# A change to a kernel

A Trainium2 kernel in raw Bass. Each change is traced through the code before it is run; then its result is given, and at the end why.

## The inputs

From the reference program:

~~~python
D_MODEL = 1024
BATCH = 1
SEQ = 256
DEPTH = 2
MIX_WIDTH = D_MODEL // 4
HEAD_DIM = 64
N_BRANCH = 4
A_WIDTH = MIX_WIDTH
A_GROUPS = A_WIDTH // HEAD_DIM
A_GROUP_DIM = A_WIDTH // A_GROUPS
A_CHUNK = 128
B_HEADS = MIX_WIDTH // HEAD_DIM
B_HEAD_DIM = HEAD_DIM
B_ROT_DIM = B_HEAD_DIM // 4
MOBA_BLOCK = 256
MOBA_TOPK = 3
MOBA_QBLK = 32
C_WIDTH = MIX_WIDTH
CONV_WIDTH = 3
D_HEADS = MIX_WIDTH // HEAD_DIM
D_NOPE = 64
D_ROPE = 32
D_V = 64
D_Q_LORA = 192
D_KV_LORA = 128
MLA_QBLK = 128
D_FF = 4 * D_MODEL
ROPE_THETA = 500000.0
NORM_EPS = 1e-6
SPLIT_SIZES = (A_WIDTH, A_WIDTH,
               B_HEADS * B_HEAD_DIM, B_HEADS * B_HEAD_DIM, B_HEADS * B_HEAD_DIM,
               C_WIDTH, C_WIDTH, C_WIDTH,
               D_Q_LORA, D_KV_LORA, D_ROPE,
               N_BRANCH * D_MODEL)
IN_COLS = (2 * A_WIDTH + 3 * B_HEADS * B_HEAD_DIM + 3 * C_WIDTH
           + D_Q_LORA + D_KV_LORA + D_ROPE + N_BRANCH * D_MODEL)
F32 = jnp.float32
def setup_inputs(seed: int = 0) -> dict:
    key = jax.random.key(seed)
    ks = jax.random.split(key, 20)
    L = DEPTH
    def nrm(k, shape, fan_in):
        return jax.random.normal(k, shape, F32) * (fan_in ** -0.5)
    def gain(k, shape):
        return 1.0 + 0.05 * jax.random.normal(k, shape, F32)
    return {
        'x': jax.random.normal(ks[0], (BATCH, SEQ, D_MODEL), F32),
        'g_pre_mix': gain(ks[1], (L, D_MODEL)),
        'w_in': nrm(ks[2], (L, D_MODEL, IN_COLS), D_MODEL),
        'a_ln_g': gain(ks[3], (L, A_WIDTH)),
        'a_ln_b': 0.02 * jax.random.normal(ks[4], (L, A_WIDTH), F32),
        'a_w_s': nrm(ks[5], (L, A_GROUPS, A_CHUNK, A_CHUNK), A_CHUNK),
        'a_b_s': gain(ks[6], (L, A_GROUPS, A_CHUNK)),
        'c_w_conv': nrm(ks[7], (L, CONV_WIDTH, C_WIDTH), CONV_WIDTH),
        'd_q_norm_g': gain(ks[8], (L, D_Q_LORA)),
        'd_w_uq': nrm(ks[9], (L, D_Q_LORA, D_HEADS, D_NOPE + D_ROPE), D_Q_LORA),
        'd_kv_norm_g': gain(ks[10], (L, D_KV_LORA)),
        'd_w_ukv': nrm(ks[11], (L, D_KV_LORA, D_HEADS, D_NOPE + D_V), D_KV_LORA),
        'w_branch': nrm(ks[12], (L, N_BRANCH, MIX_WIDTH, D_MODEL), MIX_WIDTH),
        'w_out': nrm(ks[13], (L, D_MODEL, D_MODEL), D_MODEL),
        'g_post_mix': gain(ks[14], (L, D_MODEL)),
        'g_pre_mlp': gain(ks[15], (L, D_MODEL)),
        'w_mlp_in': nrm(ks[16], (L, D_MODEL, D_FF), D_MODEL),
        'w_mlp_out': nrm(ks[17], (L, D_FF, D_MODEL), D_FF),
        'g_post_mlp': gain(ks[18], (L, D_MODEL)),
    }
def setup_inputs(seed=0):
    import zlib
    import numpy as np
    out = dict(_drawn_inputs(seed))
    spreads = {}
    factors = {'a_ln_g': 3.367, 'a_ln_b': 8.0, 'd_q_norm_g': 8.0, 'd_kv_norm_g': 4.335, 'a_b_s': 2.882}
    for name, (base, spread) in spreads.items():
        noise = np.random.default_rng([zlib.crc32(name.encode()), seed]).standard_normal(out[name].shape)
        drawn = base * np.exp(spread * noise) if base else spread * noise
        out[name] = __import__('jax').numpy.asarray(drawn.astype(out[name].dtype))
    for name, factor in factors.items():
        out[name] = (out[name] * factor).astype(out[name].dtype)
    return out
~~~

## The kernel

This version passes the check below. Parts that the changes do not touch are left out, as marked.

~~~python
from contextlib import ExitStack
import concourse.bass as bass
from concourse import mybir
F32 = mybir.dt.float32
F32R = mybir.dt.float32r
ALU = mybir.AluOpType
ACT = mybir.ActivationFunctionType
P = 128
NORM_EPS = 1e-6
LN_EPS = 1e-5
GELU_CUBE = 0.044715
GELU_SCALE = 0.7978845608028654
# ... lines 13 to 16 left out
def hybrid_trunk(nc: bass.Bass, x_in: bass.AP, g_pre_mix: bass.AP, w_in: bass.AP, a_ln_g: bass.AP,
# ... lines 18 to 22 left out
    L, D, _ = w_in.shape
    S = x_in.shape[1]
    T = S // P
    KT = D // P
    MIX = w_branch.shape[2]
    FT = MIX // P
    NB = w_branch.shape[1]
    HEADS, HD = MIX // 64, 64
    FF = w_mlp_in.shape[2]
    A_GROUPS = a_w_s.shape[1]
    D_IN = Q_LORA + KV_LORA + D_ROPE
    QK = D_NOPE + D_ROPE
    assert (T, KT, FT, NB, HEADS, A_GROUPS) == (2, 8, 2, 4, 4, 4)
    COL_AV, COL_C, COL_D = MIX, 5 * MIX, 8 * MIX
    COL_GATE = COL_D + D_IN
    CHUNK = 2048
    FFC = CHUNK // KT
    STEPS = FF // FFC
    C_D, C_FEAT, C_GATE, C_BRANCH, C_OUT, C_MLP = 4, 8, 12, 28, 32, 36
    CHUNKS = C_MLP + 2 * STEPS
    C_IN2, C_LOOP = C_MLP + 2, C_MLP + 4
# ... lines 44 to 50 stand in the diff
            return ctx.enter_context(nc.sbuf_tensor(name, shape, dt))[:]
        def sem(name):
            return ctx.enter_context(nc.semaphore(name))
        psum = ctx.enter_context(nc.psum_tensor("banks", [P, 8, 512], F32))[:]
        raw = sb("raw", [P, RAW, CHUNK // 2])
        w_hi = sb("w_hi", [P, RING, CHUNK], F32R)
        w_lo = sb("w_lo", [P, RING, CHUNK], F32R)
        x = sb("x", [P, T, D])
        xT_both = sb("xT_both", [P, KT, 2, S], F32R)
        xT_hi = xT_both[:, :, 0, :]
        xT_lo = xT_both[:, :, 1, :]
        brT_hi = sb("brT_hi", [P, NB * FT, S], F32R)
        brT_lo = sb("brT_lo", [P, NB * FT, S], F32R)
# ... lines 64 to 76 left out
        gate_th = sb("gate_th", [P, NB * 2 * KT * P])
        gate_v = gate_th.rearrange("p (i j n) -> p i j n", i=NB, j=4)
        th1 = gate_th[:, 2048:4096]
        th2 = gate_th[:, 4096:6144]
        th3 = gate_th[:, 6144:8192]
# ... lines 82 to 86 left out
        ln_g = th2[:, 1024:1280]
        ln_b = th2[:, 1280:1536]
        u2 = th2[:, 1536:2048]
        z = th3[:, 0:FT * (S + 2)].rearrange("p (f n) -> p f n", f=FT)
# ... lines 91 to 96 stand in the diff
        qTB = sb("qTB", [P, FT, S])
        kTB = sb("kTB", [P, FT, S])
        qTD = sb("qTD", [P, HEADS, S])
        kTD = sb("kTD", [P, HEADS, S])
# ... lines 101 to 105 left out
        vec_rows = sb("vec_rows", [9, P])
# ... lines 107 to 124 left out
        row_sum = sb("row_sum", [P, 2, T, HEADS])
        inv_sum = sb("inv_sum", [P, 2, T, HEADS])
        start_mark = sb("start_mark", [P, 3])
# ... lines 128 to 133 stand in the diff
        chunk_used = sem("chunk_used")
        x_landed = [sem(f"x_landed{i}") for i in range(2 * T)]
        tables_landed = sem("tables_landed")
# ... lines 137 to 143 left out
        side_landed = sem("side_landed")
        consts_ready = sem("consts_ready")
# ... lines 146 to 217 left out
        merged_ready = sem("merged_ready")
# ... lines 219 to 245 left out
        assert len(UNITS) == 16
# ... lines 247 to 251 left out
        PAIRS = STEPS // 2 - 2
# ... lines 253 to 258 left out
        def shape_of(c):
# ... lines 260 to 263 left out
            if c < C_BRANCH:
                return KT, 256
            if c < C_MLP:
                return 2, D
            return (KT, FFC) if c < C_IN2 or (c % 2 == 0 and c < CHUNKS - 3) else (2, D)
        def size_of(c):
            k, n = shape_of(c)
            return k * n
        def halves(c):
# ... lines 273 to 278 stand in the diff
        def both(c):
            return view(w_hi, c), view(w_lo, c)
        def nth(l, per_layer, i):
            return l * per_layer + i + 1
        def used(l, c):
            return nth(l, CHUNKS, c) + RING
        def split_done(l, c, i=0):
            return nth(l, HALVES, part_of(c, halves(c) - 1) + 8 * i) + 2 * RING
        def row_half(k, t, h):
            return 4 * k + 2 * t + h
        def hidden_slot(k):
            return 4 if k == STEPS - 1 else 2 * (k % 2)
        def columns(h):
            return slice(h * (D // 2), (h + 1) * (D // 2))
# ... lines 293 to 295 left out
        @block.sync
        def _(sp):
            def load(l, c, src, i=0):
                k, n = shape_of(c)
# ... lines 300 to 310 stand in the diff
                if l > 0:
                    sp.dma_start(gain_pre, g_pre_mix[l].partition_broadcast(P)).then_inc(gain_pre_landed, 16)
                for c in range(C_D):
# ... lines 314 to 320 stand in the diff
                    (vec_rows[0:6, :], c_w_conv[l].rearrange("k (f p) -> (k f) p", p=P)),
                    (vec_rows[6:7, :], d_q_norm_g[l, 0:P].unsqueeze(0)),
                    (vec_rows[7:8, 0:Q_LORA - P], d_q_norm_g[l, P:Q_LORA].unsqueeze(0)),
                    (vec_rows[8:9, :], d_kv_norm_g[l].unsqueeze(0)),
# ... lines 325 to 328 left out
                    (w_uq[0:Q_LORA - P, 1, :], d_w_uq[l, P:Q_LORA].rearrange("r h e -> r (h e)")),
                    (w_ukv, d_w_ukv[l].rearrange("r h e -> r (h e)")),
                ]
                for g in range(A_GROUPS):
                    half = 64 * (g % 2)
                    side.append((bias_s[half:half + 64, g // 2, :], a_b_s[l, g].partition_broadcast(64)))
                for dst, src in side:
                    sp.dma_start(dst, src).then_inc(side_landed, 16)
                for c in range(C_D, C_FEAT):
                    k0 = 2 * (c - C_D)
                    load(l, c, w_in_v[l, :, k0:k0 + 2, COL_D:COL_D + D_IN])
                for c in range(C_FEAT, C_GATE):
                    col = COL_C + 256 * (c - C_FEAT) if c < C_GATE - 1 else 0
                    load(l, c, w_in_v[l, :, :, col:col + 256])
                sp.wait_ge(xn_ready, nth(l, 8, row_half(0, 1, 1)))
                sp.dma_start(gain_pre, g_pre_mlp[l].partition_broadcast(P)).then_inc(gain_pre_landed, 16)
                sp.dma_start(gain_post, g_post_mix[l].partition_broadcast(P)).then_inc(gain_post_landed, 16)
# ... lines 346 to 355 left out
                load(l, C_IN2, mlp_in_v[l, 2])
                load(l, C_LOOP - 1, mlp_out_v[l, 0])
                with sp.Fori(0, PAIRS) as i:
# ... lines 359 to 362 left out
                load(l, CHUNKS - 4, mlp_in_v[l, STEPS - 1])
                for k in range(STEPS - 3, STEPS):
                    load(l, CHUNKS - STEPS + k, mlp_out_v[l, k])
                sp.wait_ge(y_scaled, nth(l, 8, row_half(0, 1, 1)))
                sp.dma_start(gain_post, g_post_mlp[l].partition_broadcast(P)).then_inc(gain_post_landed, 16)
            for t in range(T):
                for h in range(2):
                    sp.wait_ge(x_updated, 8 + nth(L - 1, 8, row_half(1, t, h)))
                    sp.dma_start(out_v[t, :, columns(h)], x[:, t, columns(h)]).then_inc(stored, 16)
            sp.wait_ge(stored, 2 * 16 * T)
        @block.scalar
# ... lines 374 to 384 stand in the diff
            def x_squares(l, k, t):
                for h in range(2):
                    if k == 0:
# ... lines 388 to 393 left out
            def y_square(l, k, t, h):
                if t == T - 1 and h == 1:
                    act.wait_ge(chunk_used, used(l, (C_MLP if k == 0 else CHUNKS) - 1))
# ... lines 397 to 401 left out
            def xT_evacuate(l, k, t, blocks=range(2)):
                for b in blocks:
                    act.wait_ge(xT_psum, nth(l, 8, row_half(k, t, b)))
                    nc.scalar.copy(xT_hi[:, 4 * b:4 * b + 4, t * P:(t + 1) * P],
                                   psum[:, 4 + 2 * t + b, :].rearrange("p (k n) -> p k n", k=4)
                                   ).then_inc(xT_hi_ready, 1)
            def gate_tanh(l, g, t):
                if t == 0:
                    act.wait_ge(gate_psum, nth(l, 8, g))
                else:
                    act.wait_ge(chunk_used, used(l, C_GATE + 2 * g + 1))
                nc.scalar.activation(gate_v[:, g // 2, 2 * t + g % 2, :], psum[:, 6 + t, :], ACT.Tanh,
                                     scale=0.5).then_inc(gate_ready, 1)
            def merged_hi(l, t):
                for b in range(2):
                    act.wait_ge(mergedT_psum, nth(l, 4, 2 * t + b))
                    nc.scalar.activation(xT_hi[:, 4 * b:4 * b + 4, t * P:(t + 1) * P],
# ... lines 419 to 426 left out
            def head_copy(l, h):
                act.wait_ge(probsT_psum, nth(l, 8, h))
                nc.scalar.copy(probsT[:, h % 2, :], psum[:, 2, 0:3 * P]).then_inc(probsT_copied, 1)
            def branch_hi(l, i, src):
                nc.scalar.copy(brT_hi[:, FT * i:FT * i + FT, :].rearrange("p f n -> p (f n)"), src
                               ).then_inc(brT_hi_ready, 1)
            def side_step(l, s):
                if C_GATE < s <= C_BRANCH and (s - C_GATE) % 2 == 0:
                    gate_tanh(l, (s - C_GATE) // 2 - 1, 0)
                if s == 4:
                    act.wait_ge(vec_psum, nth(l, 1, 0))
                    nc.scalar.copy(vec_cols, psum[:, 6, 0:9]).then_inc(vec_copied, 1)
                    act.wait_ge(wsT_psum, nth(l, 1, 0))
                    nc.scalar.copy(w_sT.rearrange("p g t -> p (g t)"), psum[:, 7, :]).then_inc(wsT_copied, 1)
                    act.wait_ge(proj_copied, nth(l, 4, 3))
                    nc.scalar.activation(av_tmp, proj[:, :, 0:MIX], ACT.Square).then_inc(av_squared, 1)
                if s == 6:
                    act.wait_ge(av_inner, nth(l, 1, 0))
                    nc.scalar.activation(av_tmp, av_tmp, ACT.Tanh, scale=GELU_SCALE).then_inc(av_tanh, 1)
                    for n, dst in enumerate((qTB, kTB)):
                        act.wait_ge(qkTB_psum, nth(l, 2, n))
                        nc.scalar.copy(dst.rearrange("p f n -> p (f n)"), psum[:, 6 + n, :]).then_inc(qkTB_copied, 1)
                if s == 8:
                    act.wait_ge(chunk_used, used(l, C_FEAT - 1))
                    for t in range(T):
                        nc.scalar.copy(d_in[:, t, :], psum[:, 4 + t, 0:D_IN]).then_inc(d_in_copied, 1)
# ... lines 453 to 457 left out
                if s == 10:
                    act.wait_ge(d_latentT_psum, nth(l, 1, 0))
                    act.wait_ge(vec_copied, nth(l, 1, 0))
                    nc.scalar.activation(cqT[:, 0, :], psum[:, 4, 0:S], ACT.Copy, scale=vec_cols[:, 6:7])
                    nc.scalar.activation(ckvT, psum[:, 4, S:2 * S], ACT.Copy, scale=vec_cols[:, 8:9])
# ... lines 463 to 475 left out
                if s == 12:
                    act.wait_ge(chunk_used, used(l, C_GATE - 1))
# ... lines 478 to 481 left out
                if s in (13, 14):
                    for n in range(2):
                        j = 2 * (s - 13) + n
                        act.wait_ge(qkTD_psum, nth(l, 4, j))
                        dst = (qTD, kTD)[j // 2][0:QK, 2 * (j % 2):2 * (j % 2) + 2, :]
# ... lines 487 to 504 left out
            def proj_copy(l, g, t):
                if t == 0:
                    act.wait_ge(proj0_psum, nth(l, 2, g))
                else:
                    act.wait_ge(chunk_used, used(l, 2 * g + 1))
                nc.scalar.copy(proj[:, t, 512 * g:512 * g + 512], psum[:, 2 * t + g, :]).then_inc(proj_copied, 1)
            nc.scalar.dma_start(gain_rows, g_pre_mix[0].rearrange("(k p) -> k p", p=P)).then_inc(gain_rows_landed, 16)
            x_squares(0, 0, 0)
            for l in range(L):
# ... lines 514 to 567 left out
                split_half(l, C_IN2, 0)
                x_squares(l, 1, 1)
                split_half(l, C_IN2, 1)
                def hidden_copy(t):
                    if t == 0:
                        act.wait_ge(hidden0_psum, nth(l, 1, 0))
                    else:
                        act.wait_ge(chunk_used, used(l, C_MLP + 1))
                    nc.scalar.copy(hidden_rows[:, t, 0:2 * FFC], psum[:, 2 * t, :]).then_inc(hidden_copied, 1)
                hidden_copy(0)
                xT_evacuate(l, 1, 1)
                split(l, C_IN2 + 1)
                split(l, C_LOOP)
                hidden_copy(1)
                def hidden_hi(k):
# ... lines 583 to 585 left out
                    act.wait_ge(relu_ready, nth(l, STEPS, k))
                    nc.scalar.activation(brT_hi[:, 2 * k:2 * k + 2, :].rearrange("p f n -> p (f n)"),
                                         hidden_relu[:, k, :], ACT.Square).then_inc(hidden_hi_ready, 1)
                def hidden_copy_part(k, i=0):
                    act.wait_ge(chunk_used, used(l, C_MLP + 2 * k - (2 if k == STEPS - 1 else 1) + 4 * i))
                    act.wait_ge(relu_ready, nth(l, STEPS, k - 1 + 2 * i))
                    bank = 4 + 2 * (k % 2)
                    nc.scalar.copy(hidden_part.rearrange("p (f n) -> p f n", f=2), psum[:, bank:bank + 2, S:2 * S]
                                   ).then_inc(part_copied, 1)
                def hidden_round(k, i=0):
                    act.wait_ge(hidden_squared, nth(l, STEPS, k + 2 * i))
                    nc.scalar.copy(brT_hi[:, hidden_slot(k):hidden_slot(k) + 2, :].rearrange("p f n -> p (f n)"),
# ... lines 598 to 609 left out
                split(l, CHUNKS - 2)
                hidden_copy_part(STEPS - 2)
                hidden_round(STEPS - 2)
                split(l, CHUNKS - 1)
                hidden_copy_part(STEPS - 1)
                hidden_round(STEPS - 1)
# ... lines 616 to 627 left out
        def _(dve):
            v = nc.vector
            def split_half(l, c, h, i=0):
                q = part_of(c, h)
# ... lines 632 to 638 stand in the diff
                    split_half(l, c, h, i)
            def normalise(l, k, t):
                if (l, k) != (0, 0):
                    dve.wait_ge(gain_pre_landed, 16 * (2 * l + k))
# ... lines 643 to 647 left out
            def xT_evacuate(l, k, t, blocks=range(2)):
                for b in blocks:
                    dve.wait_ge(xT_hi_ready, nth(l, 8, row_half(k, t, b)))
                    cut = slice(t * P, (t + 1) * P)
                    v.tensor_tensor(xT_lo[:, 4 * b:4 * b + 4, cut],
                                    psum[:, 4 + 2 * t + b, :].rearrange("p (k n) -> p k n", k=4),
                                    xT_hi[:, 4 * b:4 * b + 4, cut].bitcast(F32), ALU.subtract
                                    ).then_inc(xT_lo_ready, 1)
            def normalise_first():
                dve.wait_ge(gain_cols_psum, 1)
                v.tensor_copy(gain_cols, psum[:, 2, 0:KT]).then_inc(gain_cols_ready, 1)
# ... lines 659 to 696 left out
            def head_mask(l, h):
                scale = -(float(HD) ** -0.5 if h < 4 else float(QK) ** -0.5)
                dve.wait_ge(scores_psum, nth(l, 8, h))
                bank = psum[:, h % 2, :]
                apart(dve)
                v.tensor_tensor_reduce(probs[:, h % 2, 0:P], bank[:, 0:P], causal[:, P:2 * P], scale, 3.0e38,
                                       ALU.add, ALU.min, neg_max[:, h % 2, 0:1]).then_inc(scores_masked, 1)
                v.tensor_tensor_reduce(probs[:, h % 2, P:3 * P], bank[:, P:3 * P], causal, scale, 3.0e38,
# ... lines 705 to 714 left out
            def branch_lo(l, i, order, src):
# ... lines 716 to 720 left out
            def side_step(l, s):
# ... lines 722 to 750 left out
                if s == 7:
# ... lines 752 to 757 left out
                    wide = [P, T, MIX]
                    v.tensor_tensor(av2, av2, ln_g.unsqueeze(1).broadcast_to(wide), ALU.mult).then_inc(ln_scaled, 1)
                    dve.wait_ge(ln_scaled, nth(l, 1, 0))
                    v.tensor_tensor(av2, av2, ln_b.unsqueeze(1).broadcast_to(wide), ALU.add).then_inc(ln_ready, 1)
# ... lines 762 to 769 left out
                if s == 11:
                    dve.wait_ge(chunk_used, used(l, C_FEAT + 2))
# ... lines 772 to 775 left out
                    v.tensor_tensor(z[:, :, 2:S + 2], conv, banks[2], ALU.mult).then_inc(z_ready, 1)
# ... lines 777 to 833 left out
            def gate_unit(l, n):
                i, t, h = UNITS[n]
                if n in FREES_CHUNK:
                    dve.wait_ge(chunk_used, used(l, C_BRANCH + i))
# ... lines 838 to 844 left out
            def add_last(l, t, h):
# ... lines 846 to 848 left out
                v.tensor_tensor(merged[:, j, :], merged[:, j, :], gate_v[:, 3, j, :], ALU.add
                                ).then_inc(merged_ready, 1)
            def merged_lo(l, t):
                for b in range(2):
                    dve.wait_ge(mergedT_hi_ready, nth(l, 4, 2 * t + b))
                    cut = slice(t * P, (t + 1) * P)
# ... lines 855 to 858 left out
            v.memset(start_mark[:, 0:1], 0.0).then_inc(lo_ready, 2 * RING)
            v.memset(start_mark[:, 1:2], 0.0).then_inc(chunk_used, RING)
            v.memset(start_mark[:, 2:3], 0.0).then_inc(x_updated, 8)
            for l in range(L):
# ... lines 863 to 936 left out
                def hidden_square(k, i=0):
                    if k >= 1:
                        dve.wait_ge(hidden_lo_ready, nth(l, STEPS, k - 1 + 2 * i))
                    if k >= 2:
                        dve.wait_ge(part_copied, nth(l, STEPS - 2, k - 2 + 2 * i))
                        bank = 4 + 2 * (k % 2)
# ... lines 943 to 945 left out
                    dve.wait_ge(relu_ready, nth(l, STEPS, k + 2 * i))
                    v.scalar_tensor_tensor(hidden_sq, hidden_relu[:, k % 2, :], 0.0, hidden_relu[:, k % 2, :],
                                           ALU.max, ALU.mult).then_inc(hidden_squared, 1)
                def hidden_low(k, i=0):
                    dve.wait_ge(hidden_squared, nth(l, STEPS, k + 2 * i))
                    dve.wait_ge(hidden_hi_ready, nth(l, STEPS, k + 2 * i))
# ... lines 952 to 991 left out
        def _(pool):
            g = nc.gpsimd
            sp_tables = rope_tables.rearrange("(t p) n -> p t n", p=P)
            g.memset(ident, 0.0).then_inc(consts_ready, 1)
            pool.wait_ge(consts_ready, 1)
            g.affine_select(out=ident, in_=ident, compare_op=ALU.not_equal, fill=1.0, base=0,
                            pattern=[[-1, P]], channel_multiplier=1).then_inc(consts_ready, 1)
            g.memset(causal, 0.0).then_inc(consts_ready, 1)
            g.memset(minus_half, -0.5).then_inc(consts_ready, 1)
            g.memset(vec_rows, 0.0).then_inc(consts_ready, 1)
            g.memset(norm_eps, NORM_EPS).then_inc(consts_ready, 1)
            g.memset(ln_eps, 4 * LN_EPS).then_inc(consts_ready, 1)
            pool.wait_ge(consts_ready, 7)
            g.affine_select(out=causal[:, P:2 * P], in_=causal[:, P:2 * P], compare_op=ALU.is_ge, fill=MASKED,
                            base=0, pattern=[[-1, P]], channel_multiplier=1).then_inc(consts_ready, 1)
# ... lines 1007 to 1045 left out
        def _(pe):
            def product(dst, lhs, rhs, first, last):
                (l_hi, l_lo), (r_hi, r_lo) = lhs, rhs
                nc.tensor.matmul(dst, l_hi, r_hi, start=first, stop=False)
                nc.tensor.matmul(dst, l_hi, r_lo, start=False, stop=False)
                return nc.tensor.matmul(dst, l_lo, r_hi, start=False, stop=last)
            def wait_chunk(l, c, i=0):
                pe.wait_ge(lo_ready, split_done(l, c, i))
            def transpose_x(l, k, t):
                for b in range(2):
                    pe.wait_ge(xn_ready, nth(l, 8, row_half(k, t, b)))
                    for j in range(4):
                        kt = 4 * b + j
                        last = nc.tensor.transpose(psum[:, 4 + 2 * t + b, j * P:(j + 1) * P],
                                                   xn[:, t, kt * P:(kt + 1) * P], ident)
                    last.then_inc(xT_psum, 1)
            def transpose_merged(l, t):
                for b in range(2):
                    pe.wait_ge(merged_ready, nth(l, 4, 2 * t + b))
# ... lines 1065 to 1068 left out
            def xT(kt, cut=slice(0, S)):
                return xT_hi[:, kt, cut], xT_lo[:, kt, cut]
            def tokens(t):
                return slice(t * P, (t + 1) * P)
            def feature_major(l, c, bank, f=None):
                hi, lo = both(c)
                for f in range(2) if f is None else (f,):
                    cut = slice(f * P, (f + 1) * P)
                    for kt in range(KT):
                        last = product(psum[:, bank, f * S:(f + 1) * S], (hi[:, kt, cut], lo[:, kt, cut]), xT(kt),
                                       kt == 0, kt == KT - 1)
                return last
            def feature_major_wide(l, c, bank, f):
                hi, lo = both(c)
                cut = slice(f * P, (f + 1) * P)
                for kt in range(KT):
                    wide = (psum[:, bank, :], hi[:, kt, cut], xT_both[:, kt, :, :].rearrange("p b n -> p (b n)"))
                    narrow = (psum[:, bank, 0:S], lo[:, kt, cut], xT_hi[:, kt, :])
                    if kt < KT - 1:
                        nc.tensor.matmul(*wide, start=kt == 0, stop=False)
                        nc.tensor.matmul(*narrow, start=False, stop=False)
                    else:
# ... lines 1091 to 1096 stand in the diff
            def hidden_transposes(l, t):
                pe.wait_ge(hidden_copied, nth(l, 2, t))
                for k in range(2):
                    for f in range(2):
                        last = nc.tensor.transpose(psum[:, 1 + 2 * k, f * S + t * P:f * S + (t + 1) * P],
# ... lines 1102 to 1104 left out
            def pair_scores(l, p):
# ... lines 1106 to 1113 left out
                for h in (2 * p, 2 * p + 1):
                    n = h % 4
                    part = slice(64 * (n % 2), 64 * (n % 2) + 64)
# ... lines 1117 to 1120 left out
                for h, (q, k) in enumerate(heads):
                    nc.tensor.matmul(psum[:, h, P:3 * P], q[:, P:S], k, start=True, stop=True
# ... lines 1123 to 1131 left out
            def pair_values(l, p):
# ... lines 1133 to 1138 left out
                bank = psum[:, (3, 5)[p // 2], f * S:(f + 1) * S]
                for t in range(T):
                    for h in range(2):
# ... lines 1142 to 1144 left out
                        last = nc.tensor.matmul(bank[64 * h:64 * h + 64, t * P:S], v, probsT[:, h, 2 * t * P:(2 + t) * P],
                                                start=t == 0, stop=t == 1)
                last.then_inc(attn_psum, 1)
            def side_after(l, c):
# ... lines 1149 to 1156 left out
                if c == 5:
                    pe.wait_ge(ropeB_ready, nth(l, 1, 0))
                    pe.wait_ge(wsT_copied, nth(l, 1, 0))
                    for n in range(2):
                        for f in range(FT):
                            for t in range(T):
                                o = MIX * (1 + n) + f * P
                                last = nc.tensor.transpose(psum[:, 6 + n, f * S + t * P:f * S + (t + 1) * P],
                                                           proj[:, t, o:o + P], ident)
                        last.then_inc(qkTB_psum, 1)
                if c == 9:
                    pe.wait_ge(d_normed, nth(l, 1, 0))
                    pe.wait_ge(ssD_ready, nth(l, 4, 3))
                    for t in range(T):
                        nc.tensor.transpose(psum[:, 4, t * P:(t + 1) * P], d_in[:, t, 0:P], ident)
                        nc.tensor.transpose(psum[:, 4, S + t * P:S + (t + 1) * P],
# ... lines 1173 to 1176 left out
                if c == 10:
# ... lines 1178 to 1181 left out
                    for t in range(T):
                        dst = psum[:, 4 + t, 0:HEADS * QK]
                        nc.tensor.matmul(dst, cqT[:, 0, tokens(t)], w_uq[:, 0, :], start=True, stop=False)
                        nc.tensor.matmul(dst, cqT[:, 1, tokens(t)], w_uq[:, 1, :], start=False, stop=True
                                         ).then_inc(qD_psum, 1)
                    for t in range(T):
                        nc.tensor.matmul(psum[:, 6 + t, :], ckvT[:, tokens(t)], w_ukv, start=True, stop=True
                                         ).then_inc(kvD_psum, 1)
                if c in (12, 13):
# ... lines 1191 to 1195 left out
                    src = (qD, kD)[n]
                    for b in range(2):
                        for j in range(2):
                            for t in range(T):
                                last = nc.tensor.transpose(psum[0:QK, 4 + b, j * S + t * P:j * S + (t + 1) * P],
                                                           src[:, t, 2 * b + j, :], ident)
                        last.then_inc(qkTD_psum, 1)
                if c == 14:
                    pe.wait_ge(ln_ready, nth(l, 1, 0))
                    pe.wait_ge(qkTD_copied, nth(l, 4, 3))
                    for g in range(A_GROUPS):
                        part = slice(64 * (g % 2), 64 * (g % 2) + 64)
                        for t in range(T):
                            o = (g // 2) * S + t * P
# ... lines 1210 to 1215 left out
                    head_transpose(l, c - 14)
                if c in (13, 15, 17, 19):
                    pair_scores(l, (c - 13) // 2)
# ... lines 1219 to 1225 stand in the diff
                        kt = 4 * h + j
                        last = nc.tensor.transpose(psum[:, 6 + h, j * P:(j + 1) * P],
                                                   gain_cols[:, kt:kt + 1].broadcast_to([P, P]), ident)
                    last.then_inc(gain_psum, 1)
# ... lines 1230 to 1238 stand in the diff
                    hi, lo = both(0)
                    dst = psum[:, 0, :]
                    pe.wait_ge(xT_hi_ready, 1)
                    pe.wait_ge(hi_ready, 1)
                    for kt in range(2):
                        nc.tensor.matmul(dst, xT_hi[:, kt, tokens(0)], hi[:, kt, :], start=kt == 0, stop=False)
                    pe.wait_ge(lo_ready, split_done(0, 0) - 1)
                    for kt in range(2):
                        nc.tensor.matmul(dst, xT_hi[:, kt, tokens(0)], lo[:, kt, :], start=False, stop=False)
                    pe.wait_ge(xT_lo_ready, 1)
                    for kt in range(2):
                        nc.tensor.matmul(dst, xT_lo[:, kt, tokens(0)], hi[:, kt, :], start=False, stop=False)
                for g, t in PROJ_ORDER:
                    for kh in range(2):
                        c = 2 * g + kh
                        if (l, c, t) == (0, 0, 0):
                            first_products()
# ... lines 1256 to 1262 stand in the diff
                            kt = 4 * kh + j
                            last = product(psum[:, 2 * t + g, :], xT(kt, tokens(t)), (hi[:, j, :], lo[:, j, :]),
                                           kt == 0, kt == KT - 1)
                        if t == 1:
                            last.then_inc(chunk_used, 1)
                        elif kh == 1:
                            last.then_inc(proj0_psum, 1)
                side_after(l, 3)
                for c in range(C_D, C_FEAT):
                    wait_chunk(l, c)
                    hi, lo = both(c)
                    for t in range(T):
                        for j in range(2):
                            kt = 2 * (c - C_D) + j
                            last = product(psum[:, 4 + t, 0:D_IN], xT(kt, tokens(t)), (hi[:, j, :], lo[:, j, :]),
                                           kt == 0, kt == KT - 1)
                    last.then_inc(chunk_used, 1)
                    side_after(l, c)
                pe.wait_ge(proj_copied, nth(l, 4, 3))
                for c in range(C_FEAT, C_GATE):
                    wait_chunk(l, c)
                    feature_major(l, c, c - C_FEAT).then_inc(chunk_used, 1)
                    side_after(l, c)
                pe.wait_ge(qkvD_copied, nth(l, 1, 0))
                for c in range(C_GATE, C_BRANCH):
                    g, kh = (c - C_GATE) // 2, (c - C_GATE) % 2
                    wait_chunk(l, c)
                    hi, lo = both(c)
                    for t in range(T):
                        if kh == 0 and g >= 1:
                            pe.wait_ge(gate_ready, nth(l, 16, 2 * (g - 1) + t))
                        for j in range(4):
                            kt = 4 * kh + j
                            last = product(psum[:, 6 + t, :], xT(kt, tokens(t)), (hi[:, j, :], lo[:, j, :]),
                                           kt == 0, kt == KT - 1)
                        if kh == 1 and t == 0:
                            last.then_inc(gate_psum, 1)
                    last.then_inc(chunk_used, 1)
                    side_after(l, c)
                for n, (i, t, h) in enumerate(UNITS):
# ... lines 1303 to 1309 left out
                    elif n >= 2:
                        pe.wait_ge(gate_ready, nth(l, 16, 12 + n))
                    hi, lo = both(c)
                    for kt in range(FT):
                        b = FT * i + kt
# ... lines 1315 to 1321 stand in the diff
                    for j in range(2):
                        kt = 2 * (c - C_OUT) + j
                        last = product(psum[:, 2 * t + h, :], xT(kt, tokens(t)),
                                       (hi[:, j, columns(h)], lo[:, j, columns(h)]), kt == 0, kt == KT - 1)
# ... lines 1326 to 1336 left out
                for c in range(C_OUT, C_MLP):
# ... lines 1338 to 1341 left out
                    for h in range(2):
                        last = output(l, c, 1, h)
                        if c == C_MLP - 1 and h == 0:
                            last.then_inc(y_psum, 1)
# ... lines 1346 to 1352 stand in the diff
                        hi, lo = both(C_MLP + k)
                        for kt in range(KT):
                            if k == 0 and kt % 4 == 0:
                                pe.wait_ge(xT_lo_ready, nth(l, 8, row_half(1, t, kt // 4)))
                            last = product(psum[:, 2 * t, k * FFC:(k + 1) * FFC], xT(kt, tokens(t)),
                                           (hi[:, kt, :], lo[:, kt, :]), kt == 0, kt == KT - 1)
                        if t == 1:
# ... lines 1360 to 1368 stand in the diff
                    wait_chunk(l, c, i)
                    pe.wait_ge(hidden_lo_ready, nth(l, STEPS, k + 2 * i))
                    if first:
                        pe.wait_ge(relu_ready, nth(l, STEPS, 1))
                    hi, lo = both(c)
                    for t in tiles:
                        for h in cols:
                            for j in range(2):
                                n = hidden_slot(k) + j
                                mm = product(psum[:, 2 * t + h, :],
                                             (brT_hi[:, n, tokens(t)], brT_lo[:, n, tokens(t)]),
                                             (hi[:, j, columns(h)], lo[:, j, columns(h)]),
                                             first and j == 0, last and j == 1)
                            if t == 1 and h == 1:
# ... lines 1383 to 1391 stand in the diff
                        pe.wait_ge(relu_ready, nth(l, STEPS, 1 + b + 2 * i))
                        mlp_in(3 + b, C_LOOP + 2 * b, i).then_inc(chunk_used, 1)
                        mlp_out(1 + b, C_LOOP + 2 * b + 1, i)
                pe.wait_ge(relu_ready, nth(l, STEPS, STEPS - 3))
                mlp_in(STEPS - 1, CHUNKS - 4).then_inc(chunk_used, 1)
                for t in range(T):
                    for k in range(STEPS - TAIL, STEPS - 1):
                        mlp_out(k, CHUNKS - STEPS + k, tiles=(t,))
                    mlp_out(STEPS - 1, CHUNKS - 1, last=True, tiles=(t,), cols=(0,))
                    if t == T - 1 and l + 1 < L:
                        transpose_x(l + 1, 0, 0)
                    mlp_out(STEPS - 1, CHUNKS - 1, last=True, tiles=(t,), cols=(1,))
# ... lines 1404 to 1432 left out
~~~

## The check

Each version is built for the chip and then run in the instruction-level simulator with its race detector on. The run must end, and the outputs must be finite and agree with the reference within bounds. A version can fail by a data race, a semaphore race, a deadlock, NaN or inf, wrong values, a read of memory that it has not written, or a refusal by the build. The simulator fills memory that was never written with NaN and refuses most reads of bytes that still belong to an earlier tile. The race detector takes semaphore waits and drains, with what follows from them, as order. Queue order serves between TensorE's matmuls and transposes, except in the row-tile case below; on another engine it does not order a compute instruction's write after an earlier compute instruction's read, whatever the distance. It also counts as data races, when nothing orders them, two engines on one PSUM bank and 32-partition quadrant, reads included; two matmuls from different row tiles of one tiling mode into one bank and quadrant; and two Pool instructions in which different Q7 cores both read or both write the same 16 partitions, the cores being counted from each operand's start partition. A wait on an engine's compute instruction covers its earlier compute instructions. Most reads of SBUF or PSUM bytes last written under another tensor's name are refused, padding included.

## Change 1, to the kernel above

~~~diff
--- before.py
+++ after.py
@@ -44,7 +44,9 @@
     RAW, RING = 4, 4
     ONE_LOAD = range(C_D, C_FEAT)
     HALVES = 2 * CHUNKS - len(ONE_LOAD)
-    assert CHUNKS % RING == 0 and HALVES % RAW == 0 and STEPS % 2 == 0
+    EARLY = range(4, 8)
+    ROUNDS = (HALVES - len(EARLY)) // RAW
+    assert CHUNKS % RING == 0 and (HALVES - len(EARLY)) % RAW == 0 and STEPS % 2 == 0
     CONSTS = 8
     with ExitStack() as ctx:
         def sb(name, shape, dt=F32):
@@ -91,6 +93,7 @@
         conv = th3[:, 516:1028].rearrange("p (f n) -> p f n", f=FT)
         u_tmp = th3[:, 1028:1540]
         a_out = u_tmp
+        early = [gate_th[:, o:o + CHUNK // 2] for o in (0, 1024, 6144, 7168)]
         av2 = sb("av2", [P, T, MIX])
         av_tmp = sb("av_tmp", [P, T, MIX])
         vD = sb("vD", [P, T, HEADS * D_V])
@@ -128,6 +131,7 @@
         gain_rows = av_tmp[0:KT, 0, 0:P]
         gain_cols = sb("gain_cols", [P, KT])
         x_scratch = proj[:, 0, :]
+        early_landed = [sem(f"early_landed{s}") for s in range(len(EARLY))]
         raw_landed = [sem(f"raw_landed{s}") for s in range(RAW)]
         hi_ready = sem("hi_ready")
         lo_ready = sem("lo_ready")
@@ -273,6 +277,17 @@
             return 1 if c in ONE_LOAD else 2
         def part_of(c, h):
             return 2 * c + h - len([n for n in ONE_LOAD if n < c])
+        def in_ring(q):
+            return q if q < EARLY[0] else q - len(EARLY)
+        def out_of_ring(r):
+            return r if r < EARLY[0] else r + len(EARLY)
+        def raw_of(q):
+            return early[q - EARLY[0]] if q in EARLY else raw[:, in_ring(q) % RAW, :]
+        def landed(l, q, i=0):
+            if q in EARLY:
+                return early_landed[q - EARLY[0]], 16 * (l + 1)
+            r = in_ring(q)
+            return raw_landed[r % RAW], 16 * (l * ROUNDS + i * (8 // RAW) + r // RAW + 1)
         def view(buf, c):
             k, n = shape_of(c)
             return buf[:, c % RING, 0:k * n].rearrange("p (k n) -> p k n", k=k)
@@ -300,11 +315,14 @@
                 m = k // halves(c)
                 for h in range(halves(c)):
                     q = part_of(c, h)
-                    sp.wait_ge(lo_ready, nth(l, HALVES, q + 8 * i) + 2 * RING - RAW)
+                    if q not in EARLY:
+                        sp.wait_ge(lo_ready, nth(l, HALVES, out_of_ring(in_ring(q) - RAW) + 8 * i) + 2 * RING)
+                    elif l > 0:
+                        sp.wait_ge(merged_ready, nth(l - 1, 4, 3))
                     if c == C_GATE - 1:
                         apart(sp)
-                    dst = raw[:, q % RAW, 0:m * n].rearrange("p (k n) -> p k n", k=m)
-                    sp.dma_start(dst, src[:, h * m:(h + 1) * m, :]).then_inc(raw_landed[q % RAW], 16)
+                    dst = raw_of(q)[:, 0:m * n].rearrange("p (k n) -> p k n", k=m)
+                    sp.dma_start(dst, src[:, h * m:(h + 1) * m, :]).then_inc(landed(l, q)[0], 16)
             for h in range(2):
                 sp.dma_start(x[:, 0, columns(h)], x_v[0, :, columns(h)]).then_inc(x_landed[h], 16)
             for l in range(L):
@@ -314,7 +332,7 @@
                     g, kh = c // 2, c % 2
                     col = COL_AV + 512 * g
                     load(l, c, w_in_v[l, :, 4 * kh:4 * kh + 4, col:col + 512])
-                    if l == 0 and c == 1:
+                    if l == 0 and c == 2:
                         for h in range(2):
                             sp.dma_start(x[:, 1, columns(h)], x_v[1, :, columns(h)]).then_inc(x_landed[2 + h], 16)
                 side = [
@@ -374,11 +392,11 @@
         def _(act):
             def split_half(l, c, h, i=0):
                 q = part_of(c, h)
-                act.wait_ge(raw_landed[q % RAW], 16 * (l * (HALVES // RAW) + i * (8 // RAW) + q // RAW + 1))
+                act.wait_ge(*landed(l, q, i))
                 if h == 0:
                     act.wait_ge(chunk_used, nth(l, CHUNKS, c + 4 * i))
                 n = size_of(c) // halves(c)
-                nc.scalar.copy(w_hi[:, c % RING, h * n:(h + 1) * n], raw[:, q % RAW, 0:n]).then_inc(hi_ready, 1)
+                nc.scalar.copy(w_hi[:, c % RING, h * n:(h + 1) * n], raw_of(q)[:, 0:n]).then_inc(hi_ready, 1)
             def split(l, c, i=0):
                 for h in range(halves(c)):
                     split_half(l, c, h, i)
@@ -632,7 +650,7 @@
                 dve.wait_ge(hi_ready, nth(l, HALVES, q + 8 * i))
                 n = size_of(c) // halves(c)
                 cut = slice(h * n, (h + 1) * n)
-                v.tensor_tensor(w_lo[:, c % RING, cut], raw[:, q % RAW, 0:n],
+                v.tensor_tensor(w_lo[:, c % RING, cut], raw_of(q)[:, 0:n],
                                 w_hi[:, c % RING, cut].bitcast(F32), ALU.subtract).then_inc(lo_ready, 1)
             def split(l, c, i=0):
                 for h in range(halves(c)):
@@ -1091,6 +1109,25 @@
                         nc.tensor.matmul(*narrow, start=False, stop=False)
                         last = nc.tensor.matmul(*wide, start=False, stop=True)
                 return last
+            def wide_pair(dst, hi, lo, kt, token=slice(0, S), first=False, last=False):
+                wide = (dst.rearrange("p (b n) -> p b n", b=2)[:, :, token], hi, xT_both[:, kt, :, token])
+                narrow = (dst[:, token], lo, xT_hi[:, kt, token])
+                if not last:
+                    nc.tensor.matmul(*wide, start=first, stop=False)
+                    return nc.tensor.matmul(*narrow, start=False, stop=False)
+                nc.tensor.matmul(*narrow, start=False, stop=False)
+                return nc.tensor.matmul(*wide, start=False, stop=True)
+            def feature_major_begun(l, c, bank, f):
+                hi, lo = both(c)
+                for kt in range(KT // 2):
+                    wide_pair(psum[:, bank, :], hi[:, kt, f * P:(f + 1) * P], lo[:, kt, f * P:(f + 1) * P], kt,
+                              tokens(0), first=kt == 0)
+            def feature_major_rest(l, c, bank, f):
+                hi, lo = both(c)
+                for kt in range(KT):
+                    last = wide_pair(psum[:, bank, :], hi[:, kt, f * P:(f + 1) * P], lo[:, kt, f * P:(f + 1) * P], kt,
+                                     tokens(1) if kt < KT // 2 else slice(0, S), last=kt == KT - 1)
+                return last
             def keep_warm(n):
                 for _ in range(n):
                     nc.tensor.transpose(psum[:, 3, 0:P], ident, ident)
@@ -1219,7 +1256,7 @@
             def spread_gains():
                 pe.wait_ge(gain_rows_landed, 16)
                 nc.tensor.transpose(psum[:, 2, 0:KT], gain_rows, ident[0:KT, 0:KT]).then_inc(gain_cols_psum, 1)
-                keep_warm(3)
+                keep_warm(2)
                 pe.wait_ge(gain_cols_ready, 1)
                 for h in range(2):
                     for j in range(4):
@@ -1230,9 +1267,9 @@
             pe.wait_ge(consts_ready, 2)
             for l in range(L):
                 if l == 0:
-                    keep_warm(8)
+                    keep_warm(5)
                     spread_gains()
-                    keep_warm(5)
+                    keep_warm(6)
                     pe.wait_ge(consts_ready, CONSTS)
                     transpose_x(l, 0, 0)
                 def first_products():
@@ -1256,7 +1293,7 @@
                         pe.wait_ge(xT_lo_ready, nth(l, 8, row_half(0, t, kh)))
                         hi, lo = both(c)
                         for j in range(2 if (l, c, t) == (0, 0, 0) else 0, 4):
-                            if (c, t, j) == (3, 0, 2 if l == 0 else 0):
+                            if (c, t, j) == (3, 0, 2 if l == 0 else 2):
                                 transpose_x(l, 0, 1)
                             if t == 0 and j % 2 == 0:
                                 pe.wait_ge(lo_ready, split_done(l, c) - 1 + j // 2)
@@ -1315,7 +1352,7 @@
                         last = product(psum[:, 4 + n % 4, :], (brT_hi[:, b, tokens(t)], brT_lo[:, b, tokens(t)]),
                                        (hi[:, kt, columns(h)], lo[:, kt, columns(h)]), kt == 0, kt == FT - 1)
                     last.then_inc(chunk_used if n in FREES_CHUNK else unit_psum, 1)
-                    if n == 13:
+                    if n == 14:
                         transpose_merged(l, 0)
                 def output(l, c, t, h):
                     hi, lo = both(c)
@@ -1346,7 +1383,10 @@
                     last.then_inc(chunk_used, 1)
                 for t in range(T):
                     if t == 1:
+                        pe.wait_ge(lo_ready, split_done(l, C_IN2) - 1)
+                        feature_major_begun(l, C_IN2, 4, 0)
                         transpose_x(l, 1, 1)
+                        feature_major_begun(l, C_IN2, 5, 1)
                         hidden_transposes(l, 0)
                     for k in range(2):
                         wait_chunk(l, C_MLP + k)
@@ -1360,9 +1400,9 @@
                             last.then_inc(chunk_used, 1)
                     if t == 0:
                         last.then_inc(hidden0_psum, 1)
-                def mlp_in(k, c, i=0, f=None):
+                def mlp_in(k, c, i=0):
                     wait_chunk(l, c, i)
-                    for n in range(2) if f is None else (f,):
+                    for n in range(2):
                         last = feature_major_wide(l, c, 4 + 2 * (k % 2) + n, n)
                     return last
                 def mlp_out(k, c, i=0, first=False, last=False, tiles=range(T), cols=range(2)):
@@ -1383,9 +1423,10 @@
                                 mm.then_inc(chunk_used, 1)
                             elif last:
                                 mm.then_inc(y_psum, 1)
-                mlp_in(2, C_IN2, f=0)
+                wait_chunk(l, C_IN2)
+                feature_major_rest(l, C_IN2, 4, 0)
                 hidden_transposes(l, 1)
-                mlp_in(2, C_IN2, f=1).then_inc(chunk_used, 1)
+                feature_major_rest(l, C_IN2, 5, 1).then_inc(chunk_used, 1)
                 mlp_out(0, C_LOOP - 1, first=True)
                 with pe.Fori(0, PAIRS) as i:
                     for b in range(2):
~~~

### Trace

**Step 1. Inventory, in diff order.**
- Constants: `EARLY = range(4, 8)`, `ROUNDS`, and a new assert.
- `early`: four 1024-column views of `gate_th`, at 0, 1024, 6144 and 7168.
- `early_landed`: four semaphores.
- Helpers `in_ring`, `out_of_ring`, `raw_of`, `landed`.
- SP `load`: a new slot wait (`lo_ready`, or `merged_ready` for early halves), destination and semaphore.
- The loads of x rows 128 to 255 move from after chunk 1 to after chunk 2.
- ACT `split_half` and DVE `split_half`: source `raw_of(q)`; the ACT wait comes from `landed`.
- PE adds `wide_pair`, `feature_major_begun`, `feature_major_rest` (banks 4 and 5).
- `keep_warm` counts change (bank 3).
- Layer 1's `transpose_x(l, 0, 1)` moves from j=0 to j=2 of chunk 3.
- `transpose_merged(l, 0)` moves from unit 13 to unit 14.
- MLP: half of chunk `C_IN2` starts before `transpose_x(l, 1, 1)`; `mlp_in` loses `f`; the two remaining pieces replace the old calls.

**Step 2. Numbers.** FFC is 256 and STEPS is 16, so CHUNKS = 36 + 32 = 68 and HALVES = 136 - 4 = 132. ROUNDS = 128/4 = 32, and 128 % 4 = 0, so the assert holds. `part_of(2,0)` = 4 and `part_of(3,1)` = 7, so EARLY is exactly chunks 2 and 3. Chunk 4 has q=8. An early half holds 2 x 512 = 1024 elements, the width of a view.

**Step 3. Does the ring reuse wait name the right half?**
- q=0, layer 0: r-4 = -4, `out_of_ring` gives -4, threshold -3+8 = 5; the start memset gives 8.
- q=8: r=4, predecessor 0, threshold 1+8 = 9, the low split of half 0. Slot 0 is the same.
- q=12: r=8, predecessor r=4, half 8, slot 0. Correct.
- q=0, layer 1: nth(1,132,-4)+8 = 129+8, meaning half 128 of layer 0, r=124, slot 0. Correct.
- Loop trips add 8 halves, two rounds, with the slot unchanged.

A DVE low split follows the ACT copy through `hi_ready`, so this wait covers both readers.

**Step 4. Landing counts.** Each ring slot gets 32 loads a layer. For q=8 the ACT threshold is 16*(0+0+1+1) = 32, the second load on slot 0. For q=131, r=127: 16*32 on slot 3. Layer 1, q=0: 16*33. In the loop `i * 2` matches two loads per slot per trip. Early semaphores reach 16 and then 32. Each semaphore has one load in flight, which is what the Trainium skill asks of DMA semaphores, since partial increments of two loads would mix. Here a slot's next load waits on the split that consumed the previous one.

**Step 5. Can gate writes hit early data still being read?** `gate_tanh` for g=0 writes columns 0:512 after `gate_psum`. PE reached that product only after `wait_chunk` for chunks beyond 3, hence after the low splits of halves 4 to 7, hence after the ACT copies. The chain closes the reuse. For `z`, DVE waits `chunk_used, used(l, C_FEAT + 2)`, which PE posts after those same splits, so DVE's own earlier read is covered too.

**Step 6. Layer 1 refill.** `sp.wait_ge(merged_ready, nth(l - 1, 4, 3))` is threshold 4 in layer 1, posted by the last `add_last`, which reads `gate_v[:, 3, j, :]`. A wait on an engine's compute instruction covers its earlier compute instructions, and gate products on DVE feed those adds. ACT's tanh writes precede them by `gate_ready`. All are one tensor name, `gate_th`, so the naming rule is met.

**Step 7. Other users of those columns.** `conv` and `u_tmp` lie at 6660 to 7684 and `z` at 6144 to 6660. Where the two padding columns of `z` are zeroed is left out, as are lines 82 to 86 and the hidden buffers. A zeroing at layer start, or a hidden buffer in these columns, would collide. The printed lines show neither, so this stays an open risk.

**Step 8. Moved loads of x.** Halves 4 and 5 carry no wait in layer 0, so SP reaches the x loads after halves 0 to 5 without needing any split. No cycle arises.

**Step 9. Warm-up.** `keep_warm` only transposes `ident` into bank 3. The later groups there open with `start`. No wait was removed.

**Step 10. Layer 1 transposes at j=2.** Before them PE now waits for the first half of chunk 3 at j=0. Could ACT be stuck in `xT_evacuate(1, 0, 1)` before splitting that half? The ACT order lies in left-out lines 514 to 567. Layer 0 already uses j=2, so that order must work there; a different order in layer 1 cannot be ruled out. The banks (6, 7) are not the projection's (0 to 3).

**Step 11. Merged transposes after unit 14.** Unit 14 uses bank 6, and by the `4 + n % 4` rotation its predecessor there is unit 10. Does unit 14 need something that follows the transposes? Its weights come from a branch chunk and its bank from an earlier gate unit, neither downstream of `mergedT_psum`. The transposes' own waits on `merged_ready` move with them.

**Step 12. Early start of C_IN2 (chunk 38).** The wait is `split_done - 1`, the first half, kt 0 to 3, which is exactly what `begun` reads. For tokens 0, PE waited in the t=0 pass for `xT_lo_ready` of both blocks. That also frees banks 4 and 5, whose readers were the ACT high copy and the DVE subtraction. The following `transpose_x(l, 1, 1)` writes banks 6 and 7; `hidden_transposes` writes 1 and 3; the t=1 products write bank 2. Nothing printed touches 4 or 5 in between.

**Step 13. Written-bits.** `begun` kt=0 opens with `start` on columns 0:128 and 256:384. The Trainium skill's PSUM page says such a matmul clears the bits of the whole 2 KiB bank on the written quadrants. `rest` then runs kt 0 to 3 on tokens 1 with `start=False`: columns 128:256 and 384:512 have clear bits, so the first wide product overwrites and the narrow one adds to 128:256. For kt 4 to 7 all columns are set and accumulate. Each token gets eight wide and eight narrow products, the same sums as before. No second `start` reaches either bank meanwhile.

**Step 14. Operands.** The wide destination is [128, 2, 128] within one bank, the moving operand `xT_both[:, kt, :, token]` the same shape; the full case has 512 columns. Dim 0 steps partitions.

**Step 15. Deadlock in the MLP.** ACT runs `split_half(C_IN2, 0)`, `x_squares(1, 1)`, `split_half(C_IN2, 1)`, `hidden_copy(0)`, `xT_evacuate(1, 1)`. The first needs chunk 34 used, posted earlier. PE's new wait therefore precedes everything ACT needs from PE except that and `hidden0_psum`, both already posted. The DVE order is left out; a low split of the first half placed after its `xT_evacuate(l, 1, 1)` would hang.

**Step 16. Tail.** `feature_major_rest(...5, 1)` returns the last wide matmul, so `chunk_used` is counted once. The other `mlp_in` callers pass no `f`.

**Step 17. Weighing.** No printed line yields a fault. The riskiest new access is the DMA into `gate_th`, closed by `merged_ready` for refills and by the `lo_ready` chain for overwrites. What remains is unseen users of those columns (a race) and the unseen ACT and DVE orders (a hang). A pass is forecast.

Verdict before the run: it passes the check (chance of passing: 75 in 100).

### Result

The version failed with a data race.

~~~text
RaceCondition: Single-core race (core 0)
WRITE(vec_rows) without proper synchronization with prior op WRITE(vec_rows) which is Pool instruction #10, but this WRITE is only synchronized with Pool instructions through #4. The current op is SDMA packets on HWDGE queue of SP (qSPDynamicHW) engines 0,1,2,3,4,5 (#12 on engine 0).
Prior Instruction I-2724 :  PL Memset out=[dt.float32@vec_rows_set:[[128, 9], [1, 128]]] mode=Const constant=0  update:S[consts_ready]++1
Current Instruction I-68 :  SP DMACopy out=[dt.float32@vec_rows_set:[[128, 6], [1, 128]]] in=[dt.float32@in_c_w_conv_dram_set:[[128, 6], [1, 128]]] queue=qSPDynamicHW mode=Copy oob_is_err=True cce_op=AluOpType.bypass single_packet=False ant_dge_precooked=True  update:S[side_landed]+=16
~~~

## Trying a fix

The layer-0 DMA of `c_w_conv` into `vec_rows[0:6, :]` overwrites Pool's memset of `vec_rows`. That memset is Pool #10, SP is ordered only through Pool #4, and #12 counts the DMA on engine 0. Before the change, `load` made halves 4 to 7 wait for the low splits of halves 0 to 3; for half 7 the threshold was 8+8-4 = 12. The new `if q not in EARLY` drops these waits in layer 0. Halves 0 to 3 need only 5 to 8, all given by the start memset, so SP reaches `side` before any split. The side DMAs need the order of threshold 12 back. Placed before their loop, it covers every side destination in both layers, where a `consts_ready` wait would cover only Pool's memsets, and early weight loads stay ahead.

~~~diff
--- before.py
+++ after.py
@@ -351,4 +351,5 @@
                     half = 64 * (g % 2)
                     side.append((bias_s[half:half + 64, g // 2, :], a_b_s[l, g].partition_broadcast(64)))
+                sp.wait_ge(lo_ready, split_done(l, 1))
                 for dst, src in side:
                     sp.dma_start(dst, src).then_inc(side_landed, 16)
~~~

`split_done(l, 1)` is nth(l, 132, 3) + 8: 12 in layer 0 and 144 in layer 1, the thresholds half 7 used to wait for, so the side DMAs regain the order of the passing version. The split of half 3 needs no side load there, so no new cycle is expected. The early refill of `gate_th` and the unseen ACT and DVE orders may still hide a second fault. Chance of passing: 77 in 100.

The patched version passed the check.

The pass confirms that the added order cures the race; the patched version was not run on a chip. The early weight loads stay. "The side DMAs need the order of threshold 12 back" asks too much: this race needs only an order after the `vec_rows` memset, which `sp.wait_ge(consts_ready, CONSTS)` would state directly. The patch also holds the side loads until four low splits are done, and behind them chunk 4's load, whose own wait asks for one.

## Why change 1 failed

The check takes semaphore waits and drains, with what follows from them, as order, and the message finds none from Pool's memset to this DMA. The Trainium skill's architecture page agrees that engines synchronise only through semaphores.

Before the change, the order came as a side effect of raw-buffer reuse. Likely PE's wait on `consts_ready, CONSTS` before the x transposes carried it, through the vector work behind them; the vector order is not printed.

A chip is exposed too: a late memset would zero the loaded convolution weights and norm gains. Which of the two lands last there was not run.

The trace in hindsight. Step 8 is true as far as it goes, but it stopped short. It found that "SP reaches the x loads after halves 0 to 5 without needing any split" and tested only for a cycle. It never continued down the same queue to `sp.dma_start(dst, src).then_inc(side_landed, 16)`, nor asked which later SP instruction had relied on the dropped wait. Step 3 had already noted, for half 0, that the start memset alone satisfies the wait.

Step 9's "No wait was removed" holds for PE's warm-up, but no step listed the four `lo_ready` waits that layer 0 lost on SP. Step 17's "No printed line yields a fault" is therefore false, and so are its list of what remains and its forecast of a pass. The open risks in steps 7, 10 and 15 were not the fault: the patched version leaves them as they were and passes. The ring counts, landing counts and written-bits in steps 3, 4 and 13 recount correctly.

To carry over. When a change drops a wait so that loads can start earlier, follow that queue to its later instructions and check that each is still ordered, directly or through other waits, after every earlier access that conflicts with it.
